# Moving the routing-weight normalisation and per-expert sums from the Vector engine to GpSimd, with the round-order tables re-laid out around it

A Trainium2 kernel in raw Bass, reviewed for correctness before it was run.

## The reference

~~~python
import jax, jax.numpy as jnp
from jax import lax
import numpy as np
D_MODEL = 1024
BATCH = 1
SEQ = 256
DEPTH = 1
SC_WIDTH = D_MODEL
CONV_K = 3
GMLP_WIDTH = D_MODEL
GMLP_GROUPS = 8
GMLP_GROUP_DIM = GMLP_WIDTH // GMLP_GROUPS
CHUNK = 128
N_EXPERTS = 32
TOP_K = 4
D_FF = D_MODEL
SWIGLU_LIMIT = 7.0
SWIGLU_ALPHA = 1.702
MOE_BLOCK = 256
NORM_EPS = 1e-6
D_IN = 3 * SC_WIDTH + 2 * GMLP_WIDTH + 2 * D_MODEL
kernel_name = "hybrid_conv_gmlp_moe_adaln_trunk"
def rms_norm(x, g):
    xf = x.astype(jnp.float32)
    y = xf * lax.rsqrt(jnp.mean(xf * xf, axis=-1, keepdims=True) + NORM_EPS)
    return (y * g.astype(jnp.float32)).astype(x.dtype)
def layer_norm(x, g):
    xf = x.astype(jnp.float32)
    mu = jnp.mean(xf, axis=-1, keepdims=True)
    xc = xf - mu
    var = jnp.mean(xc * xc, axis=-1, keepdims=True)
    return (xc * lax.rsqrt(var + NORM_EPS) * g.astype(jnp.float32)).astype(x.dtype)
def modulate(h, shift, scale):
    return h * (1 + scale) + shift
def causal_dwconv3(z, w):
    z1 = jnp.pad(z, ((0, 0), (1, 0), (0, 0)))[:, :-1]
    z2 = jnp.pad(z, ((0, 0), (2, 0), (0, 0)))[:, :-2]
    return w[0] * z2 + w[1] * z1 + w[2] * z
def chunked_spatial_gate(u, v, w_s, b_s):
    bsz, seq, _ = v.shape
    vc = v.reshape(bsz, seq // CHUNK, CHUNK, GMLP_GROUPS, GMLP_GROUP_DIM)
    mask = jnp.tril(jnp.ones((CHUNK, CHUNK), dtype=w_s.dtype))
    s = jnp.einsum("gts,bnsgc->bntgc", w_s * mask, vc) + b_s.T[:, :, None]
    return u * s.reshape(bsz, seq, GMLP_WIDTH)
def hybrid_mixer(h, w_in, conv_w, w_s, b_s, ln_v_g, w_out):
    z = h @ w_in
    o1 = SC_WIDTH
    o2 = 2 * SC_WIDTH
    o3 = 3 * SC_WIDTH
    o4 = o3 + GMLP_WIDTH
    o5 = o4 + GMLP_WIDTH
    o6 = o5 + D_MODEL
    sc_x, sc_b, sc_c = z[..., :o1], z[..., o1:o2], z[..., o2:o3]
    u, v = z[..., o3:o4], z[..., o4:o5]
    gate_a, gate_b = z[..., o5:o6], z[..., o6:]
    y_a = sc_b * causal_dwconv3(sc_c * sc_x, conv_w)
    u = jax.nn.gelu(u, approximate=False)
    v = layer_norm(jax.nn.gelu(v, approximate=False), ln_v_g)
    y_b = chunked_spatial_gate(u, v, w_s, b_s)
    m = jax.nn.sigmoid(gate_a) * y_a + jax.nn.sigmoid(gate_b) * y_b
    return m @ w_out
def moe_ffn(h, router_w, router_b, w_gu, b_gu, w_dn, b_dn):
    n_tok, d = h.shape
    logits = (h @ router_w + router_b).astype(jnp.float32)
    top_logit, top_e = lax.top_k(logits, TOP_K)
    top_w = jax.nn.softmax(top_logit, axis=-1)
    n_assign = n_tok * TOP_K
    flat_e = top_e.reshape(-1)
    order = jnp.argsort(flat_e)
    sorted_e = flat_e[order]
    sorted_tok = order // TOP_K
    sorted_w = top_w.reshape(-1)[order].astype(h.dtype)
    counts = jnp.bincount(flat_e, length=N_EXPERTS)
    padded = (counts + MOE_BLOCK - 1) // MOE_BLOCK * MOE_BLOCK
    pad_end = jnp.cumsum(padded)
    pad_start = pad_end - padded
    grp_start = jnp.cumsum(counts) - counts
    dest = pad_start[sorted_e] + (jnp.arange(n_assign) - grp_start[sorted_e])
    n_blocks = -(-n_assign // MOE_BLOCK) + N_EXPERTS
    row_tok = jnp.zeros((n_blocks * MOE_BLOCK,), jnp.int32).at[dest].set(sorted_tok)
    block_e = jnp.minimum(
        jnp.searchsorted(pad_end, jnp.arange(n_blocks) * MOE_BLOCK, side="right"), N_EXPERTS - 1)
    xb = h[row_tok].reshape(n_blocks, MOE_BLOCK, d)
    def expert_block(args):
        xs, e = args
        gu = xs @ w_gu[e] + b_gu[e]
        gate, up = gu[:, :D_FF], gu[:, D_FF:]
        gate = jnp.minimum(gate, SWIGLU_LIMIT)
        up = jnp.clip(up, -SWIGLU_LIMIT, SWIGLU_LIMIT)
        act = gate * jax.nn.sigmoid(SWIGLU_ALPHA * gate) * (up + 1)
        return act @ w_dn[e] + b_dn[e]
    yb = lax.map(expert_block, (xb, block_e)).reshape(-1, d)
    y_sorted = yb[dest] * sorted_w[:, None]
    return jax.ops.segment_sum(y_sorted, sorted_tok, num_segments=n_tok)
def setup_inputs(seed: int = 0) -> dict:
    key = jax.random.key(seed)
    ks = jax.random.split(key, 19)
    def nrm(k, shape, std):
        return jax.random.normal(k, shape, jnp.float32) * std
    return {
        "x": nrm(ks[0], (BATCH, SEQ, D_MODEL), 1.0),
        "c": nrm(ks[1], (BATCH, D_MODEL), 1.0),
        "w_ada": nrm(ks[2], (DEPTH, D_MODEL, 6 * D_MODEL), 0.5 * D_MODEL ** -0.5),
        "b_ada": nrm(ks[3], (DEPTH, 6 * D_MODEL), 0.1),
        "norm_mix_g": 1.0 + nrm(ks[4], (DEPTH, D_MODEL), 0.05),
        "w_in": nrm(ks[5], (DEPTH, D_MODEL, D_IN), D_MODEL ** -0.5),
        "conv_w": nrm(ks[6], (DEPTH, CONV_K, SC_WIDTH), CONV_K ** -0.5),
        "w_spatial": nrm(ks[7], (DEPTH, GMLP_GROUPS, CHUNK, CHUNK), CHUNK ** -0.5),
        "b_spatial": 1.0 + nrm(ks[8], (DEPTH, GMLP_GROUPS, CHUNK), 0.1),
        "ln_v_g": 1.0 + nrm(ks[9], (DEPTH, GMLP_WIDTH), 0.05),
        "w_out": nrm(ks[10], (DEPTH, D_MODEL, D_MODEL), D_MODEL ** -0.5),
        "norm_ffn_g": 1.0 + nrm(ks[11], (DEPTH, D_MODEL), 0.05),
        "router_w": nrm(ks[12], (DEPTH, D_MODEL, N_EXPERTS), D_MODEL ** -0.5),
        "router_b": nrm(ks[13], (DEPTH, N_EXPERTS), 0.01),
        "w_gate_up": nrm(ks[14], (DEPTH, N_EXPERTS, D_MODEL, 2 * D_FF), D_MODEL ** -0.5),
        "b_gate_up": nrm(ks[15], (DEPTH, N_EXPERTS, 2 * D_FF), 0.02),
        "w_down": nrm(ks[16], (DEPTH, N_EXPERTS, D_FF, D_MODEL), D_FF ** -0.5),
        "b_down": nrm(ks[17], (DEPTH, N_EXPERTS, D_MODEL), 0.02),
        "final_norm_g": 1.0 + nrm(ks[18], (D_MODEL,), 0.05),
    }
def reference(x, c, w_ada, b_ada, norm_mix_g, w_in, conv_w, w_spatial, b_spatial, ln_v_g,
              w_out, norm_ffn_g, router_w, router_b, w_gate_up, b_gate_up, w_down, b_down,
              final_norm_g):
    bsz, seq, d = x.shape
    cond = jax.nn.silu(c)
    for l in range(DEPTH):
        mod = (cond @ w_ada[l] + b_ada[l])[:, None, :]
        sh_m, sc_m, g_m, sh_f, sc_f, g_f = jnp.split(mod, 6, axis=-1)
        h = modulate(rms_norm(x, norm_mix_g[l]), sh_m, sc_m)
        x = x + g_m * hybrid_mixer(h, w_in[l], conv_w[l], w_spatial[l], b_spatial[l],
                                   ln_v_g[l], w_out[l])
        h = modulate(rms_norm(x, norm_ffn_g[l]), sh_f, sc_f)
        y = moe_ffn(h.reshape(-1, d), router_w[l], router_b[l], w_gate_up[l], b_gate_up[l],
                    w_down[l], b_down[l])
        x = x + g_f * y.reshape(bsz, seq, d)
    return rms_norm(x, final_norm_g)
_drawn_inputs = setup_inputs
def setup_inputs(seed=0):
    import zlib
    import numpy as np
    out = dict(_drawn_inputs(seed))
    spreads = {}
    factors = {'b_spatial': 3.601, 'ln_v_g': 6.097, 'router_b': 11.754, 'b_gate_up': 8.0, 'b_down': 8.0}
    for name, (base, spread) in spreads.items():
        noise = np.random.default_rng([zlib.crc32(name.encode()), seed]).standard_normal(out[name].shape)
        drawn = base * np.exp(spread * noise) if base else spread * noise
        out[name] = __import__('jax').numpy.asarray(drawn.astype(out[name].dtype))
    for name, factor in factors.items():
        out[name] = (out[name] * factor).astype(out[name].dtype)
    return out
~~~

## The kernel before

This version passed the check below.

Parts that the change does not touch are left out, as marked.

~~~python
import concourse.bass as bass
from concourse import mybir
from contextlib import ExitStack
def hybrid_trunk(nc, x_in, c_in, w_ada, b_ada, norm_mix_g, w_in, conv_w, w_spatial, b_spatial, ln_v_g,
                 w_out, norm_ffn_g, router_w, router_b, w_gate_up, b_gate_up, w_down, b_down,
                 final_norm_g, out):
    f32r = mybir.dt.float32r
    f32, i32, u32, bf16 = mybir.dt.float32, mybir.dt.int32, mybir.dt.uint32, mybir.dt.bfloat16
    ALU, ACT, AX = mybir.AluOpType, mybir.ActivationFunctionType, mybir.AxisListType
    ds = bass.ds
    P = 128
    DEPTH, D, D_IN = w_in.shape
    T = x_in.shape[1]
    E = router_w.shape[2]
    FF = w_down.shape[2]
    NG = w_spatial.shape[1]
    TOP_K = 4
    LIMIT, ALPHA, EPS = 7.0, 1.702, 1e-6
    TA = T // P
    KT = D // P
    HALF = 512
    NH = D // HALF
    CAP = 32
    MAXR = T // CAP
    NQ = P // CAP
    QC = D // NQ
    KQ = QC // P
    ALL_ROUNDS = T * TOP_K // CAP + E
    QW = HALF // P
    assert DEPTH == 1 and T == 2 * P and D == 2 * HALF and FF == D and NG == KT and E == 32
    SC_X, SC_B, SC_C, U_, V_, GATE_A, GATE_B = range(7)
    SECTIONS = [SC_C, SC_X, SC_B, GATE_A, U_, GATE_B]
    NS = len(SECTIONS)
    UW = KT * HALF
    RING = 3
    SLOTS = 12
    EARLY = 10
    SPLITS = 2
    WEIGHED_IN = [(0, V_), (0, SC_C), (0, GATE_A), (0, U_), (0, GATE_B), (1, SC_C), (1, SC_B), (1, GATE_A)]
    ADA_WEIGHED = {at: (1 + n // 4, n % 4) for n, at in enumerate(WEIGHED_IN)}
    HALVES_AFTER = {(0, SC_C): (0, 1, 2), (0, SC_B): (3, 4), (0, GATE_A): (5, 6), (1, SC_C): (7, 8), (1, SC_X): (9, 10),
                    (1, SC_B): (11, 12), (1, GATE_A): (13, 14), (1, GATE_B): (15,)}
    ADA_HALVES = 16
    ADA_SUMMED = {(0, GATE_B): 1, (1, U_): 2}
    BIAS_ADDED = {(1, SC_C): 1, (1, U_): 2}
# ... lines 46 to 50 left out
    PARTS = 2
    units[0:4 + NH] = [("ada", 0, 0), ("ada", 0, 1), ("in", V_, 0), ("ada", 0, 2), ("ada", 0, 3), ("in", V_, 1)]
    split_units = [n for n, u in enumerate(units) if u[0] != "ada"]
    V_PIECES = KT // PARTS
# ... lines 55 to 58 left out
    NU = len(units)
    ctx = ExitStack()
    with ctx:
        def sb(name, shape, dt=f32):
            return ctx.enter_context(nc.sbuf_tensor(name, shape, dt))
        def sem(name):
            return ctx.enter_context(nc.semaphore(name))
        with ExitStack() as early:
            def sb1(name, shape, dt=f32):
                return early.enter_context(nc.sbuf_tensor(name, shape, dt))
# ... lines 69 to 78 left out
        W = sb("W", [P, EARLY * UW])
# ... lines 80 to 84 left out
        HV = sb("HV", [P, TA, D])
        mod = sb("mod", [P, 3, HALF])
        EW = sb("EW", [P, 3 * HALF])
        b_gu = sb("b_gu", [P, HALF])
        ident = sb("ident", [P, P])
        iota = sb("iota", [P, CAP])
        pos = sb("pos", [P, TA, E])
        wts = sb("wts", [P, TA, E])
        cols = sb("cols", [P, 7 * KT])
        stat = sb("stat", [P, 64])
# ... lines 95 to 110 left out
        shm = late[:, 7 * P + 2 * E + KT:7 * P + 2 * E + 2 * KT]
        scm = late[:, 7 * P + 2 * E + 2 * KT:7 * P + 2 * E + 3 * KT]
        lng = late[:, 7 * P + 2 * E + 3 * KT:7 * P + 2 * E + 4 * KT]
        sig = late[:, 8 * P:8 * P + HALF]
        stmp = late[:, 8 * P + HALF:8 * P + 2 * HALF]
        junk = [tmp[:, D:2 * D], tmp[:, 2 * D:3 * D]]
        hf = tmp[:, D:3 * D].rearrange("p (k t) -> p k t", t=T)
        rows = EW[0:8 * KT, HALF:HALF + P]
        row_sum = stat[:, 58:59]
        gffn = EW[0:64, 2 * HALF:3 * HALF]
        gffn_all = EW[:, 2 * HALF:3 * HALF]
        gate = [sig, stmp]
        b_dn = EW[:, 0:HALF]
        part = EW[:, 2 * HALF:2 * HALF + T]
        wT = EW[:, 2 * HALF + T:2 * HALF + 2 * T]
        onehot = mod[:, 0, 0:8 * E].rearrange("p (n e) -> p n e", e=E)
        logits = mod[:, 0, 8 * E:10 * E].rearrange("p (a e) -> p a e", a=TA)
        mask = mod[:, 0, 10 * E:11 * E].bitcast(bf16).rearrange("p (a e) -> p a e", a=TA)
        top = mod[:, 0, 12 * E:12 * E + 16].rearrange("p (a j) -> p a j", a=TA)
        topi = mod[:, 0, 12 * E + 16:12 * E + 32].bitcast(u32).rearrange("p (a j) -> p a j", a=TA)
        topf = mod[:, 0, 12 * E + 32:12 * E + 48].rearrange("p (a j) -> p a j", a=TA)
        topw = mod[:, 0, 12 * E + 48:12 * E + 56].rearrange("p (a j) -> p a j", a=TA)
        negm = mod[:, 0, 12 * E + 56:12 * E + 58]
        esum = mod[:, 0, 12 * E + 58:12 * E + 60]
        shl = mod[:, 0, 12 * E + 64:13 * E + 64]
        over = mod[:, 0, 0:E * (MAXR - 1)].rearrange("p (e m) -> p e m", e=E)
        nover = mod[:, 0, E * (MAXR - 1):E * MAXR]
        FIXED = 2
        def order_row(i):
            return mod[:, 0, E * i:E * i + E] if i < 7 else mod[:, 0, E * (i + 1):E * (i + 2)]
        handicap, rank_at = mod[:, 1, 7 * E:8 * E], mod[:, 1, 8 * E:9 * E]
        key, key_turned, ahead, rank_row, hit_id, hit_more = [order_row(i) for i in range(6)]
        id_row, more_row, unit_row, upto, passed, hit_round, round_row = [order_row(6 + i) for i in range(7)]
        rank_col, id_col, more_col, owner, expert_col, place_rank = [stat[:, 51 + i:52 + i] for i in range(6)]
        rounds = mod[0:1, 1, 0:6 * E + 1].bitcast(i32)
        pcol = stat[:, 50:51]
        n_rounds = rounds[:, 0:E]
        freed = rounds[:, E:2 * E]
        total = rounds[:, 2 * E:2 * E + 1]
        expert_of = rounds[:, 3 * E:3 * E + ALL_ROUNDS + 1]
        expert_at = rounds[:, 5 * E + 1:6 * E + 1]
        UNITS = 6
        PLACE = ("spare", 2, 1, 8, 9, 0, 3, 4, 5, 6, 7, "trio")
        TURN = 2
        TURNS = (E - 2) // TURN
        USES = TURN * UNITS // SLOTS
# ... lines 157 to 166 left out
        def down_row(u, k):
            return unit_pair(u)[:, k // KQ, (k % KQ) * D:(k % KQ + 1) * D]
        def paired(v):
            return v.rearrange("p (c q) -> p q c", q=KQ)
        def halves(v):
            return v.rearrange("p (q c) -> p q c", q=KQ)
        work = trio[:, 1, :]
        S = work[:, 0:256].rearrange("p (a s) -> p a s", a=TA)
        Sw = work[:, 256:512].rearrange("p (a s) -> p a s", a=TA)
        gfq = work[:, 640:640 + QC]
        sel = work[:, 896:896 + P].rearrange("p (j s) -> p j s", j=4)
        hg = work[:, 1024:1024 + QC]
        hTg = work[:, 1280:1280 + QC].rearrange("p (q s) -> p q s", q=KQ)
        actT = work[:, 1536:1536 + QC].rearrange("p (q s) -> p q s", q=KQ)
        wts4 = work[:, 1536:1536 + TA * P].rearrange("p (a n) -> p a n", a=TA)
        SwT = work[:, 1792:1792 + T]
        yw = EW[:, HALF + QC:HALF + 2 * QC]
        gs, sg, ua = EW[:, 0:QC], EW[:, HALF:HALF + QC], EW[:, 2 * HALF:2 * HALF + QC]
        gfin = unit_pair(UNITS * (E - 2) + 2)[:, 0, 0:D]
        B = [ctx.enter_context(nc.psum_tensor(f"B{n}", [P, HALF], f32)) for n in range(8)]
        Yb = [B[0:NH], B[NH:2 * NH]]
        GU, Ub, Db, Xb = B[4], B[5], B[6], B[7]
        G = GU[:, 0:QC]
# ... lines 190 to 203 left out
        scale_ready = sem("scale_ready"); hT_dve = sem("hT_dve")
        wsT_done = sem("wsT_done"); wsT_ready = sem("wsT_ready")
        v_done = sem("v_done"); v_part = sem("v_part"); v_gelu = sem("v_gelu"); v_mu = sem("v_mu"); v_sq = sem("v_sq")
        v_var = sem("v_var"); v_std = sem("v_std"); v_ready = sem("v_ready")
        sec_done = sem("sec_done")
        sec_act = sem("sec_act")
        sec_dve = sem("sec_dve")
        sp_done = sem("sp_done"); sp_used = sem("sp_used"); m_sum = sem("m_sum"); mh_ready = sem("mh_ready"); m_ready = sem("m_ready")
        hh_ready = sem("hh_ready"); hl_ready = sem("hl_ready")
        mix_done = sem("mix_done"); gm_sb = sem("gm_sb")
        x2_ready = sem("x2_ready"); xs_ready = sem("xs_ready"); x2_sq = sem("x2_sq"); x2_var = sem("x2_var"); x2_std = sem("x2_std")
        fs_row = sem("fs_row"); fs_done = sem("fs_done"); fh_done = sem("fh_done")
        fhT_done = sem("fhT_done"); fhT_ready = sem("fhT_ready"); shl_done = sem("shl_done"); shl_ready = sem("shl_ready"); h2_ready = sem("h2_ready"); h2T_done = sem("h2T_done"); h2T_act = sem("h2T_act"); h2T_dve = sem("h2T_dve")
        part_done = sem("part_done"); part_ready = sem("part_ready"); lg_done = sem("lg_done")
        top_ready = sem("top_ready"); exp_done = sem("exp_done"); mask_ready = sem("mask_ready")
        wts_ready = sem("wts_ready"); rank_done = sem("rank_done"); wT_done = sem("wT_done")
        wT_ready = sem("wT_ready"); table_ready = sem("table_ready"); order_ready = sem("order_ready"); list_ready = sem("list_ready"); c_order = sem("c_order"); x_added = sem("x_added"); y_zero = sem("y_zero"); pos_moved = sem("pos_moved"); over_ready = sem("over_ready")
        yw_ready = sem("yw_ready"); spread_out = sem("spread_out"); c_eps = sem("c_eps"); gf_used = sem("gf_used")
        s_unit = [sem(f"s_unit{n}") for n in range(SLOTS)]; s_last = sem("s_last")
        s_ready = sem("s_ready"); sw_ready = sem("sw_ready"); sel_ready = sem("sel_ready")
        gathered = sem("gathered"); hg_ready = sem("hg_ready"); hTg_done = sem("hTg_done")
        hTg_ready = sem("hTg_ready"); gu_done = sem("gu_done"); gmin_ready = sem("gmin_ready")
        sig_ready = sem("sig_ready"); gs_ready = sem("gs_ready"); swT_done = sem("swT_done")
        swT_ready = sem("swT_ready"); clip_done = sem("clip_done")
        act_ready = sem("act_ready"); actT_done = sem("actT_done"); actT_ready = sem("actT_ready")
        down_done = sem("down_done"); released = sem("released")
        y_all = sem("y_all"); x3_sq = sem("x3_sq"); x3_var = sem("x3_var"); x3_std = sem("x3_std"); o_ready = sem("o_ready"); xg_ready = sem("xg_ready"); oa_ready = sem("oa_ready"); rst_ready = sem("rst_ready")
        ba = b_ada[0].rearrange("(i j n) -> j i n", i=3, j=4)
        ada_v = w_ada[0].rearrange("(q k p) n -> q p k n", k=2, p=P)
        in_v = w_in[0].rearrange("(k p) n -> p k n", p=P)
        out_v = w_out[0].rearrange("(k p) n -> p k n", p=P)
        gu_v = w_gate_up[0].rearrange("e (g p q) n -> e g p (q n)", p=P, q=KQ)
        dn_v = w_down[0].rearrange("e (h g p q) n -> e h p g (q n)", h=2, p=P, q=KQ)
        bgu_v = b_gate_up[0].rearrange("e (s g c) -> g e s c", s=2, g=NQ)
        SS, VAR, STD, RST = 0, 4, 6, 8
        VS, NMU, VSS, VVAR, VSTD, VRST = 10, 14, 16, 18, 20, 22
        SS2, VAR2, STD2, RST2 = 24, 30, 32, 34
        SS3, VAR3, STD3, RST3 = 36, 42, 44, 46
        WARM = 49
        EPS_AT = 48
# ... lines 244 to 249 left out
        ASIDE = (3, 4)
# ... lines 251 to 257 left out
        def tenant_of(n):
            return max((o for o in range(n) if o not in ASIDE and place(o) == place(n)), default=None)
        ada_half_at = [raw[:, 2 * UW:2 * UW + UW // 2], raw[:, 2 * UW + UW // 2:3 * UW], spare[:, UW // 2:UW]]
        def raw_slot(n):
# ... lines 262 to 288 left out
        def _(sp):
# ... lines 290 to 296 left out
            for n, (kind, s, h) in enumerate(units):
# ... lines 298 to 340 left out
                if n == split_units[6]:
                    sp.dma_start(bs_all, b_spatial[0].partition_broadcast(P)).then_inc(s_bs, 16)
                    for j in range(4):
                        sp.dma_start(mod[32 * j:32 * j + 32, 1:3, :], ba[j][1:3].partition_broadcast(32)).then_inc(s_bada_rest, 16)
                if n == split_units[10]:
                    gf = norm_ffn_g[0].rearrange("(j n) -> j n", j=NH)
# ... lines 347 to 404 left out
        def _(pool):
            done = [0]
            def one(ins, signal):
                ins.then_inc(pool_step, 1)
                done[0] += 1
                pool.wait_ge(pool_step, done[0])
                if signal is not None:
                    pool.nop().then_inc(signal, 1)
            G_ = nc.gpsimd
            one(G_.memset(ident[:, :], 0.0), None)
            one(G_.affine_select(out=ident[:, :], in_=ident[:, :], compare_op=ALU.not_equal, fill=1.0,
                                 base=0, pattern=[[-1, P]], channel_multiplier=1), c_ident)
            one(G_.iota(iota[:, :], pattern=[[1, CAP]], base=0, channel_multiplier=0,
                        allow_small_or_imprecise_dtypes=True), c_iota)
            one(G_.iota(pcol, pattern=[[1, 1]], base=0, channel_multiplier=1,
                        allow_small_or_imprecise_dtypes=True), c_pcol)
            one(G_.memset(stat[:, EPS_AT:EPS_AT + 1], EPS), c_eps)
            pool.wait_ge(s_ws, 16)
            one(G_.affine_select(out=ws_nat, in_=ws_nat, compare_op=ALU.is_ge, fill=0.0,
                                 base=0, pattern=[[0, NG], [-1, P]], channel_multiplier=1), ws_masked)
            one(G_.memset(below, 1.0), None)
            one(G_.affine_select(out=below, in_=below, compare_op=ALU.is_gt, fill=0.0,
                                 base=0, pattern=[[1, P]], channel_multiplier=-1), None)
            one(G_.memset(ones, 1.0), None)
            one(G_.memset(stack, 0.0), None)
            for j in range(4):
                v = stack[32 * j:32 * j + 32, :]
                one(G_.affine_select(out=v, in_=v, compare_op=ALU.not_equal, fill=1.0,
                                     base=0, pattern=[[-1, E]], channel_multiplier=1), c_late if j == 3 else None)
            pool.wait_ge(lg_done, 1)
            one(G_.memset(yw, 0.0), y_zero)
            one(G_.memset(SwT, 0.0), y_zero)
            one(G_.iota(handicap, pattern=[[-1, E]], base=0, channel_multiplier=0,
                        allow_small_or_imprecise_dtypes=True), None)
            for q in range(FIXED):
                one(G_.memset(handicap[:, q:q + 1], float(E * E * (FIXED - q))), None)
            one(G_.iota(rank_at[:, 0:FIXED], pattern=[[1, FIXED]], base=0, channel_multiplier=0,
                        allow_small_or_imprecise_dtypes=True), None)
            thirds = rank_at[:, FIXED:E].rearrange("p (g t) -> p t g", t=3)
            few = (E - FIXED) // 3
            MILD = 2
            for to, n, step, base in ((thirds[:, 0, 0:MILD], MILD, 1, FIXED + few - MILD), (thirds[:, 0, MILD:few], few - MILD, 1, FIXED),
                                      (thirds[:, 1, :], few, -1, E - 1), (thirds[:, 2, :], few, 1, FIXED + few)):
                one(G_.iota(to, pattern=[[step, n]], base=base, channel_multiplier=0,
                            allow_small_or_imprecise_dtypes=True), c_order if base == FIXED + few else None)
            pool.nop().then_inc(yw_ready, 1)
            pool.nop().then_inc(swT_ready, 1)
        @block.scalar
        def _(act):
            A = nc.scalar.activation
            act.dma_start(rows[4 * KT:5 * KT, :], c_in[0].rearrange("(k p) -> k p", p=P)).then_inc(s_rows, 16)
            act.dma_start(rows[0:KT, :], norm_mix_g[0].rearrange("(k p) -> k p", p=P)).then_inc(s_rows, 16)
            act.dma_start(rows[KT:4 * KT, :], conv_w[0].rearrange("j (k p) -> (j k) p", p=P)).then_inc(s_rows, 16)
            act.dma_start(rows[5 * KT:7 * KT, :], b_ada[0][0:2 * D].rearrange("(k p) -> k p", p=P)).then_inc(s_rows, 16)
            act.dma_start(rows[7 * KT:8 * KT, :], ln_v_g[0].rearrange("(k p) -> k p", p=P)).then_inc(s_rows, 16)
            act.wait_ge(cols_ready, 1)
            A(cT, cols[:, 4 * KT:5 * KT], ACT.Silu).then_inc(silu_done, 1)
            act.wait_ge(s_x, 16)
            for a in range(TA):
                A(junk[a], x_sb[:, a, :], ACT.Square, accum_out=stat[:, SS + a:SS + a + 1]).then_inc(x_sq, 1)
            act.wait_ge(x_var, 1)
            A(stat[:, STD:STD + TA], stat[:, VAR:VAR + TA], ACT.Sqrt).then_inc(x_std, 1)
            def split_high(j, cs=None):
                n = split_units[j]
                src = raw_slot(n).rearrange("p (k n) -> p k n", k=KT)
                for c in range(pieces[j]) if cs is None else cs:
                    if j < PARTS and c < pieces[j] // 2:
                        act.wait_ge(s_first[j], 16)
# ... lines 473 to 538 left out
            for h in range(NH):
                for q in range(4):
                    A(gate[h][32 * q:32 * q + 32, :], mod[32 * h:32 * h + 32, 1, :], ACT.Copy).then_inc(gm_sb, 1)
            A(stat[:, WARM:WARM + 1], stat[:, VVAR:VVAR + 1], ACT.Sqrt).then_inc(act_step, 1)
            for n in range(TA * NH):
# ... lines 544 to 559 left out
            for a in range(TA):
                A(topw[:, a, :], top[:, a, 0:TOP_K], ACT.Exp, bias=negm[:, a:a + 1],
                  accum_out=esum[:, a:a + 1]).then_inc(exp_done, 1)
            act.wait_ge(gathered, 1)
            A(halves(hg), paired(Db[:, 0:QC]), ACT.Copy).then_inc(hg_ready, 1)
            act.wait_ge(wT_done, 1)
            A(wT, B[7][:, 0:T], ACT.Copy).then_inc(wT_ready, 1)
            def one_round(n):
                act.wait_ge(gmin_ready, n + 1)
                A(sg, gs, ACT.Sigmoid, scale=ALPHA).then_inc(sig_ready, 1)
                act.wait_ge(gathered, n + 2)
                A(halves(hg), paired(Db[:, 0:QC]), ACT.Copy).then_inc(hg_ready, 1)
                act.wait_ge(actT_done, n + 1)
                A(actT, Xb[:, 0:QC].rearrange("p (q s) -> p q s", q=KQ), ACT.Copy).then_inc(actT_ready, 1)
                act.wait_ge(swT_done, n + 1)
                A(SwT, Ub[:, 0:T], ACT.Copy).then_inc(swT_ready, 1)
# ... lines 576 to 603 left out
        def _(dve):
            V = nc.vector
# ... lines 606 to 615 left out
            dve.wait_ge(c_ident, 1)
            V.tensor_reduce(row_sum, ident[:, 0:P:32], AX.X, ALU.add).then_inc(sums_ready, 1)
            dve.wait_ge(silu_done, 1)
            V.tensor_copy(cond, cT.unsqueeze(2).broadcast_to([P, KT, 32])).then_inc(cond_ready, 1)
            dve.wait_ge(x_sq, TA)
            V.tensor_scalar(stat[:, VAR:VAR + TA], stat[:, SS:SS + TA], 1.0 / D, EPS, ALU.mult, ALU.add).then_inc(x_var, 1)
            dve.wait_ge(x_std, 1)
            step(V.reciprocal(stat[:, RST:RST + TA], stat[:, STD:STD + TA]))
            for a in range(TA):
                V.tensor_scalar(HV[:, a, :], x_sb[:, a, :], stat[:, RST + a:RST + a + 1], None, ALU.mult).then_inc(xn_ready, 1)
            def add_bias(i):
                if i == 1:
                    dve.wait_ge(s_bada_rest, 64)
                dve.wait_ge(ada_summed, i)
                V.tensor_tensor(mod[:, i, :], B[7][:, :], mod[:, i, :], ALU.add).then_inc(mod_ready, 1)
            def split_low(j, cs=None):
                src = raw_slot(split_units[j]).rearrange("p (k n) -> p k n", k=KT)
                for c in range(pieces[j]) if cs is None else cs:
# ... lines 634 to 643 left out
            for side in range(PARTS):
                k0 = side * KT // PARTS
                ks = slice(k0, k0 + KT // PARTS)
                for g in range(2):
                    dve.wait_ge(ada_used, 2 * side + g + 1)
                    if side > 0:
                        dve.wait_ge(modT_done, g + 1)
                    V.tensor_copy(mod[:, g, :], first_bank(side, g)[:, :]).then_inc(part_row, 1)
                if side == PARTS - 1:
                    V.memset(cond[:, 0, :], 1.0).then_inc(ones_ready, 1)
# ... lines 654 to 667 left out
            def weigh(i, q):
# ... lines 669 to 671 left out
                for k in range(2):
                    w = ada_half_at[(c + k) % 3].rearrange("p (j n) -> p j n", j=4)
                    dve.wait_ge(s_ada[(c + k) % 3], 16 * ((c + k) // 3 + 1))
                    if q + k == 0:
                        V.tensor_scalar(weighed[:, :, :], w, cT[:, 0:1], None, ALU.mult).then_inc(ada_half, 1)
                    else:
                        V.scalar_tensor_tensor(weighed[:, :, :], w, cT[:, 2 * q + k:2 * q + k + 1], weighed[:, :, :], ALU.mult, ALU.add).then_inc(ada_half, 1)
                    dve.wait_ge(ada_half, c + k + 1)
                if q == 3:
                    dve.nop().then_inc(weighed_ready, 1)
            split_low(2)
            weigh(*ADA_WEIGHED[0, V_])
            split_low(3)
            dve.wait_ge(v_gelu, TA * NH)
            step(V.tensor_tensor(stat[:, NMU:NMU + TA], stat[:, VS:VS + 4:2], stat[:, VS + 1:VS + 4:2], ALU.add))
            V.tensor_scalar(stat[:, NMU:NMU + TA], stat[:, NMU:NMU + TA], -1.0 / D, None, ALU.mult).then_inc(v_mu, 1)
            dve.wait_ge(v_sq, TA)
            V.tensor_scalar(stat[:, VVAR:VVAR + TA], stat[:, VSS:VSS + TA], 1.0 / D, EPS, ALU.mult, ALU.add).then_inc(v_var, 1)
# ... lines 690 to 762 left out
            dve.wait_ge(mod_ready, 2)
            V.scalar_tensor_tensor(mod[0:64, 2, :], mod[0:64, 2, :], 1.0, gffn, ALU.add, ALU.mult).then_inc(fs_row, 1)
            dve.wait_ge(fs_row, 1)
            for g in range(NQ):
                V.tensor_copy(gfq[CAP * g:CAP * g + CAP, :], mod[64 + 32 * (g // 2):96 + 32 * (g // 2), 2, (g % 2) * QC:(g % 2) * QC + QC]).then_inc(gf_used, 1)
            dve.wait_ge(s_bdn, 16 * TA * NH)
            step(V.tensor_copy(gffn_all[0:2 * E, :], mod[2 * E:4 * E, 2, :]))
            step(V.tensor_tensor(b_dn[0:2 * E, :], b_dn[0:2 * E, :], gffn_all[0:2 * E, :], ALU.mult))
            V.tensor_tensor(b_dn[2 * E:4 * E, :], b_dn[2 * E:4 * E, :], mod[2 * E:4 * E, 2, :], ALU.mult).then_inc(gf_used, 1)
            for n in range(TA * NH):
                a, h = n % TA, n // TA
# ... lines 774 to 786 left out
            dve.wait_ge(x2_std, 1)
            step(V.reciprocal(stat[:, RST2:RST2 + TA], stat[:, STD2:STD2 + TA]))
            def h_norm(h, a):
                cs = slice(h * HALF, (h + 1) * HALF)
# ... lines 791 to 799 left out
            for a in range(TA):
                step(V.scalar_tensor_tensor(logits[:, a, :], B[6][:, T + a * E:T + (a + 1) * E], stat[:, RST2 + a:RST2 + a + 1],
                                            shl, ALU.mult, ALU.add))
            for a in range(TA):
                step(V.max(top[:, a, :], logits[:, a, :]))
            V.tensor_scalar(negm, top[:, :, 0], -1.0, None, ALU.mult).then_inc(top_ready, 1)
            for a in range(TA):
                step(V.max_index(topi[:, a, :], top[:, a, :], logits[:, a, :]))
            step(V.tensor_copy(topf, topi))
            oh = onehot.rearrange("p (a j) e -> p a j e", a=TA)
            for a in range(TA):
                step(V.tensor_tensor(oh[:, a], iota[:, 0:E].unsqueeze(1).broadcast_to([P, TOP_K, E]),
                                     topf[:, a, 0:TOP_K].unsqueeze(2).broadcast_to([P, TOP_K, E]), ALU.is_equal))
            for a in range(TA):
                V.tensor_reduce(mask[:, a, :], oh[:, a].rearrange("p j e -> p e j"), AX.X, ALU.max).then_inc(mask_ready, 1)
            h_norm(1, 1)
            dve.wait_ge(exp_done, TA)
            dve.wait_ge(mask_ready, TA)
            step(V.reciprocal(esum, esum))
            step(V.tensor_tensor(topw, topw, esum.unsqueeze(2).broadcast_to([P, TA, TOP_K]), ALU.mult))
            for a in range(TA):
                step(V.tensor_tensor(oh[:, a], oh[:, a], topw[:, a, :].unsqueeze(2).broadcast_to([P, TOP_K, E]), ALU.mult))
            dve.wait_ge(rank_done, 1)
            step(V.scalar_tensor_tensor(pos[:, :, :], ranks[:, 0:TA * E].rearrange("p (a e) -> p a e", a=TA), 1.0, mask, ALU.add, ALU.mult))
            step(V.tensor_scalar(pos[:, :, :], pos[:, :, :], -1.0, None, ALU.add))
            def select(e):
                for a in range(TA):
                    V.tensor_scalar(S[:, a, :].rearrange("p (g s) -> p g s", g=NQ), iota[:, :].unsqueeze(1).broadcast_to([P, NQ, CAP]),
                                    pos[:, a, ds(e, 1)], None, ALU.is_equal).then_inc(s_ready, 1)
            def select_weighted(e):
                for a in range(TA):
                    V.tensor_scalar(Sw[:, a, :].rearrange("p (g s) -> p g s", g=NQ), iota[:, :].unsqueeze(1).broadcast_to([P, NQ, CAP]),
                                    pos[:, a, ds(e, 1)], wts[:, a, ds(e, 1)], ALU.is_equal, ALU.mult).then_inc(sw_ready, 1)
            def select_bias(e):
                V.tensor_copy(sel, ident[:, :].rearrange("p (g e) -> p g e", g=NQ)[:, :, ds(e, 1)].broadcast_to([P, NQ, CAP])).then_inc(sel_ready, 1)
            dve.wait_ge(c_iota, 1)
            dve.wait_ge(c_ident, 1)
            select(0)
            for a in range(TA):
                V.tensor_reduce(wts[:, a, :], oh[:, a].rearrange("p j e -> p e j"), AX.X, ALU.add).then_inc(wts_ready, 1)
            dve.wait_ge(wts_ready, TA)
            V.tensor_copy(wts4.rearrange("p a (r e) -> p a r e", e=E), wts[:, :, :].unsqueeze(2).broadcast_to([P, TA, P // E, E])).then_inc(wts_ready, 1)
            step(V.scalar_tensor_tensor(over, ranks[:, TA * E:TA * E + E].unsqueeze(2).broadcast_to([P, E, MAXR - 1]), 1.0 / CAP,
                                        iota[:, 1:MAXR].unsqueeze(1).broadcast_to([P, E, MAXR - 1]), ALU.mult, ALU.is_gt))
            step(V.tensor_reduce(nover, over, AX.X, ALU.add))
            V.tensor_scalar(n_rounds[:, 0:FIXED], nover[0:1, 0:FIXED], 1.0, None, ALU.add).then_inc(table_ready, 1)
            select_weighted(0)
            select_bias(0)
            dve.wait_ge(sw_ready, TA)
            V.tensor_scalar(pos[:, :, 0:1], pos[:, :, 0:1], -float(CAP), None, ALU.add).then_inc(pos_moved, 1)
            dve.wait_ge(hTg_done, 1)
            V.tensor_copy(hTg, G[:, 0:QC].rearrange("p (q s) -> p q s", q=KQ)).then_inc(hTg_ready, 1)
            dve.wait_ge(c_order, 1)
            step(V.scalar_tensor_tensor(key, nover, float(E), handicap, ALU.mult, ALU.add))
            step(V.transpose(key_turned, key))
            step(V.tensor_scalar(ahead, key, key_turned[:, 0:1], 0.0, ALU.is_gt, ALU.add, accum_out=rank_col))
            step(V.transpose(key_turned, rank_at))
            step(V.transpose(rank_row, rank_col.broadcast_to([P, E])))
            step(V.scalar_tensor_tensor(hit_more, rank_row, key_turned[:, 0:1], nover, ALU.is_equal, ALU.mult, accum_out=more_col))
            step(V.scalar_tensor_tensor(hit_id, rank_row, key_turned[:, 0:1], iota[:, 0:E], ALU.is_equal, ALU.mult, accum_out=id_col))
            step(V.transpose(more_row, more_col.broadcast_to([P, E])))
            step(V.transpose(id_row, id_col.broadcast_to([P, E])))
            V.tensor_copy(expert_at, id_row[0:1, :]).then_inc(order_ready, 1)
            step(V.memset(unit_row, 1.0))
            step(V.tensor_tensor_scan(upto, unit_row, more_row, 0.0, ALU.add, ALU.add))
            V.tensor_scalar(freed, upto[0:1, :], float(UNITS), -float(UNITS), ALU.mult, ALU.add).then_inc(order_ready, 1)
            V.tensor_scalar(n_rounds[:, FIXED:E], more_row[0:1, FIXED:E], 1.0, None, ALU.add).then_inc(order_ready, 1)
            V.tensor_copy(total, upto[0:1, E - 1:E]).then_inc(table_ready, 1)
            dve.wait_ge(c_pcol, 1)
            step(V.tensor_scalar(passed, upto, pcol[:, 0:1], 0.0, ALU.is_le, ALU.add, accum_out=owner))
            step(V.scalar_tensor_tensor(hit_round, iota[:, 0:E], owner, id_row, ALU.is_equal, ALU.mult, accum_out=expert_col))
            step(V.transpose(round_row, expert_col.broadcast_to([P, E])))
            for n in range(0, ALL_ROUNDS + 1, E):
                k = min(E, ALL_ROUNDS + 1 - n)
                V.tensor_copy(expert_of[:, n:n + k], round_row[n:n + 1, 0:k]).then_inc(list_ready, 1)
            dve.wait_ge(list_ready, 3)
            def one_round(n):
                e = dve.value_load(expert_of[0:1, ds(n + 1, 1)], min_val=0, max_val=E - 1)
                dve.wait_ge(gathered, n + 1)
                dve.wait_ge(pos_moved, n + 1)
                select(e)
                dve.wait_ge(gu_done, n + 1)
                V.tensor_scalar(halves(gs), paired(GU[:, 0:QC]), LIMIT, None, ALU.min).then_inc(gmin_ready, 1)
                V.tensor_scalar(halves(ua), paired(GU[:, QC:2 * QC]), LIMIT, -LIMIT, ALU.min, ALU.max).then_inc(clip_done, 1)
                dve.wait_ge(sig_ready, n + 1)
                V.tensor_tensor(gs, gs, sg, ALU.mult).then_inc(gs_ready, 1)
                dve.wait_ge(gs_ready, n + 1)
                dve.wait_ge(clip_done, n + 1)
                V.scalar_tensor_tensor(ua, ua, 1.0, gs, ALU.add, ALU.mult).then_inc(act_ready, 1)
                dve.wait_ge(hTg_done, n + 2)
                V.tensor_copy(hTg, G[:, 0:QC].rearrange("p (q s) -> p q s", q=KQ)).then_inc(hTg_ready, 1)
                dve.wait_ge(swT_done, n + 1)
                select_weighted(e)
                select_bias(e)
                dve.wait_ge(sw_ready, TA * n + 2 * TA)
                V.tensor_scalar(pos[:, :, ds(e, 1)], pos[:, :, ds(e, 1)], -float(CAP), None, ALU.add).then_inc(pos_moved, 1)
                dve.wait_ge(down_done, n + 1)
                V.tensor_tensor(yw, Db[:, 0:QC], gfq, ALU.mult).then_inc(yw_ready, 1)
            dve.wait_ge(table_ready, 2)
            n_all = dve.value_load(total, min_val=E, max_val=ALL_ROUNDS)
# ... lines 900 to 908 left out
            def inverse(a):
                dve.wait_ge(x3_std, a + 1)
                V.reciprocal(stat[:, RST3 + a:RST3 + a + 1], stat[:, STD3 + a:STD3 + a + 1]).then_inc(rst_ready, 1)
                dve.wait_ge(rst_ready, a + 1)
            def output(a, h):
# ... lines 914 to 923 left out
        def _(pe):
            M = nc.tensor.matmul
            WARM_FIRST, WARM_SPLIT, WARM_RANK = 40, 8, 16
            TR = nc.tensor.transpose
# ... lines 928 to 1076 left out
            def spread(dst, i, j, signal):
                rows_ = slice(32 * j, 32 * j + 32)
                M(dst[:, :], ident[rows_, 32 * j:32 * j + 1].broadcast_to([32, P]), mod[rows_, i, :], start=True, stop=True).then_inc(signal, 1)
            def turn_x(h, a):
                for q in range(QW):
# ... lines 1082 to 1144 left out
            t.then_inc(x_added, 1)
            pe.wait_ge(mask_ready, TA)
            pe.wait_ge(h2_ready, TA)
            M(ranks[:, 0:E], below, mask[:, 0, :], start=True, stop=True)
            M(ranks[:, E:2 * E], below, mask[:, 1, :], start=True, stop=False)
            M(ranks[:, E:2 * E], ones, mask[:, 0, :], start=False, stop=True)
            M(ranks[:, 2 * E:3 * E], ones, mask[:, 0, :], start=True, stop=False)
            M(ranks[:, 2 * E:3 * E], ones, mask[:, 1, :], start=False, stop=True).then_inc(rank_done, 1)
            def gather():
                for a in range(TA):
# ... lines 1155 to 1169 left out
            gather()
            pe.wait_ge(wts_ready, TA + 1)
            for a in range(TA):
                t = TR(B[7][:, a * P:(a + 1) * P], wts4[:, a, :], ident[:, :])
            t.then_inc(wT_done, 1)
            pe.wait_ge(hg_ready, 1)
            pe.wait_ge(table_ready, 1)
# ... lines 1177 to 1222 left out
            def one_round(r, turns, split):
                n = pe.snap(rnd, min_val=0, max_val=ALL_ROUNDS)
                u0 = UNITS * r
                pe.wait_ge(sel_ready, n + 1)
                pe.wait_ge(hTg_ready, n + 1)
                bias()
                stream(GU, hTg, gate_up_row, u0, turns, False).then_inc(gu_done, 1)
                pe.wait_ge(yw_ready, n + 1)
                pe.wait_ge(s_ready, TA * n + 2 * TA)
                gather()
                pe.wait_ge(gu_done, n + 1)
                pe.nop().then_inc(released, 1)
                wait_outputs(n)
                scatter(n)
# ... lines 1237 to 1239 left out
                turn(G, hg, hTg_done)
                pe.wait_ge(sw_ready, TA * n + TA)
                pe.wait_ge(swT_ready, n + 1)
                for a in range(TA):
                    t = TR(Ub[:, a * P:(a + 1) * P], Sw[:, a, :], ident[:, :])
                t.then_inc(swT_done, 1)
                pe.wait_ge(actT_ready, n + 1)
                stream(Db[:, 0:QC], actT, down_row, u0 + NQ, turns, True, split).then_inc(down_done, 1)
                pe.wait_ge(down_done, n + 1)
                pe.nop().then_inc(released, 1)
                pe.reg_add(rnd, rnd, 1)
            def expert(e, r, turns, split=False):
# ... lines 1252 to 1261 left out
            pe.wait_ge(swT_ready, n + 1)
            pe.wait_ge(hTg_ready, n + 1)
            wait_outputs(n)
            scatter(n, last=True)
_INS = ["x", "c", "w_ada", "b_ada", "norm_mix_g", "w_in", "conv_w", "w_spatial", "b_spatial", "ln_v_g",
        "w_out", "norm_ffn_g", "router_w", "router_b", "w_gate_up", "b_gate_up", "w_down", "b_down",
        "final_norm_g"]
def kernel(**inputs):
# ... lines 1270 to 1275 left out
    for name in _INS:
        a = _np.ascontiguousarray(inputs[name])
        arrays[f"in_{name}_dram"] = a
        args.append(nc.dram_tensor(f"in_{name}_dram", a.shape, _mybir.dt.from_np(a.dtype), kind="ExternalInput").ap())
    shape = tuple(inputs["x"].shape)
    args.append(nc.dram_tensor("out_0_dram", shape, _mybir.dt.float32, kind="ExternalOutput").ap())
# ... lines 1282 to 1285 left out
~~~

## The change

The Vector engine is the busy engine between the router logits and the first expert round, so the top-k weight work leaves it. The Vector engine keeps the reciprocal of `esum` and signals `esum_ready`. GpSimd then scales `topw`, weights the one-hot rows, adds the four slots pairwise through `pairs`, and writes `wts` and `wts4`. Meanwhile the Vector engine goes straight on to positions, overflow counts and the expert order. `over` and `nover` move to other columns of `mod`, and `select_weighted(0)` moves later, behind `wts_ready`.

~~~diff
--- before.py
+++ after.py
@@ -122,8 +122,9 @@
         gate = [sig, stmp]
         b_dn = EW[:, 0:HALF]
         part = EW[:, 2 * HALF:2 * HALF + T]
         wT = EW[:, 2 * HALF + T:2 * HALF + 2 * T]
+        pairs = mod[:, 2, 0:4 * E].rearrange("p (a j e) -> p a j e", a=TA, j=2)
         onehot = mod[:, 0, 0:8 * E].rearrange("p (n e) -> p n e", e=E)
         logits = mod[:, 0, 8 * E:10 * E].rearrange("p (a e) -> p a e", a=TA)
         mask = mod[:, 0, 10 * E:11 * E].bitcast(bf16).rearrange("p (a e) -> p a e", a=TA)
         top = mod[:, 0, 12 * E:12 * E + 16].rearrange("p (a j) -> p a j", a=TA)
@@ -132,10 +133,10 @@
         topw = mod[:, 0, 12 * E + 48:12 * E + 56].rearrange("p (a j) -> p a j", a=TA)
         negm = mod[:, 0, 12 * E + 56:12 * E + 58]
         esum = mod[:, 0, 12 * E + 58:12 * E + 60]
         shl = mod[:, 0, 12 * E + 64:13 * E + 64]
-        over = mod[:, 0, 0:E * (MAXR - 1)].rearrange("p (e m) -> p e m", e=E)
-        nover = mod[:, 0, E * (MAXR - 1):E * MAXR]
+        over = mod[:, 1, 9 * E:(8 + MAXR) * E].rearrange("p (e m) -> p e m", e=E)
+        nover = mod[:, 0, 14 * E:15 * E]
         FIXED = 2
         def order_row(i):
             return mod[:, 0, E * i:E * i + E] if i < 7 else mod[:, 0, E * (i + 1):E * (i + 2)]
         handicap, rank_at = mod[:, 1, 7 * E:8 * E], mod[:, 1, 8 * E:9 * E]
@@ -215,9 +216,9 @@
         fs_row = sem("fs_row"); fs_done = sem("fs_done"); fh_done = sem("fh_done")
         fhT_done = sem("fhT_done"); fhT_ready = sem("fhT_ready"); shl_done = sem("shl_done"); shl_ready = sem("shl_ready"); h2_ready = sem("h2_ready"); h2T_done = sem("h2T_done"); h2T_act = sem("h2T_act"); h2T_dve = sem("h2T_dve")
         part_done = sem("part_done"); part_ready = sem("part_ready"); lg_done = sem("lg_done")
         top_ready = sem("top_ready"); exp_done = sem("exp_done"); mask_ready = sem("mask_ready")
-        wts_ready = sem("wts_ready"); rank_done = sem("rank_done"); wT_done = sem("wT_done")
+        wts_ready = sem("wts_ready"); esum_ready = sem("esum_ready"); rank_done = sem("rank_done"); wT_done = sem("wT_done")
         wT_ready = sem("wT_ready"); table_ready = sem("table_ready"); order_ready = sem("order_ready"); list_ready = sem("list_ready"); c_order = sem("c_order"); x_added = sem("x_added"); y_zero = sem("y_zero"); pos_moved = sem("pos_moved"); over_ready = sem("over_ready")
         yw_ready = sem("yw_ready"); spread_out = sem("spread_out"); c_eps = sem("c_eps"); gf_used = sem("gf_used")
         s_unit = [sem(f"s_unit{n}") for n in range(SLOTS)]; s_last = sem("s_last")
         s_ready = sem("s_ready"); sw_ready = sem("sw_ready"); sel_ready = sem("sel_ready")
@@ -448,8 +449,20 @@
                 one(G_.iota(to, pattern=[[step, n]], base=base, channel_multiplier=0,
                             allow_small_or_imprecise_dtypes=True), c_order if base == FIXED + few else None)
             pool.nop().then_inc(yw_ready, 1)
             pool.nop().then_inc(swT_ready, 1)
+            pool.wait_ge(esum_ready, 1)
+            pool.wait_ge(mask_ready, TA)
+            one(G_.tensor_tensor(topw, topw, esum.unsqueeze(2).broadcast_to([P, TA, TOP_K]), ALU.mult), None)
+            per_expert = onehot.rearrange("p (a j) e -> p a j e", a=TA)
+            for a in range(TA):
+                one(G_.tensor_tensor(per_expert[:, a], per_expert[:, a], topw[:, a, :].unsqueeze(2).broadcast_to([P, TOP_K, E]), ALU.mult), None)
+            for a in range(TA):
+                one(G_.tensor_tensor(pairs[:, a], per_expert[:, a, 0:2], per_expert[:, a, 2:4], ALU.add), None)
+            one(G_.tensor_tensor(wts[:, :, :], pairs[:, :, 0], pairs[:, :, 1], ALU.add), None)
+            pool.nop().then_inc(wts_ready, 1)
+            pool.nop().then_inc(wts_ready, 1)
+            one(G_.tensor_copy(wts4.rearrange("p a (r e) -> p a r e", e=E), wts[:, :, :].unsqueeze(2).broadcast_to([P, TA, P // E, E])), wts_ready)
         @block.scalar
         def _(act):
             A = nc.scalar.activation
             act.dma_start(rows[4 * KT:5 * KT, :], c_in[0].rearrange("(k p) -> k p", p=P)).then_inc(s_rows, 16)
@@ -811,15 +824,12 @@
                 step(V.tensor_tensor(oh[:, a], iota[:, 0:E].unsqueeze(1).broadcast_to([P, TOP_K, E]),
                                      topf[:, a, 0:TOP_K].unsqueeze(2).broadcast_to([P, TOP_K, E]), ALU.is_equal))
             for a in range(TA):
                 V.tensor_reduce(mask[:, a, :], oh[:, a].rearrange("p j e -> p e j"), AX.X, ALU.max).then_inc(mask_ready, 1)
+            dve.wait_ge(exp_done, TA)
+            V.reciprocal(esum, esum).then_inc(esum_ready, 1)
             h_norm(1, 1)
-            dve.wait_ge(exp_done, TA)
             dve.wait_ge(mask_ready, TA)
-            step(V.reciprocal(esum, esum))
-            step(V.tensor_tensor(topw, topw, esum.unsqueeze(2).broadcast_to([P, TA, TOP_K]), ALU.mult))
-            for a in range(TA):
-                step(V.tensor_tensor(oh[:, a], oh[:, a], topw[:, a, :].unsqueeze(2).broadcast_to([P, TOP_K, E]), ALU.mult))
             dve.wait_ge(rank_done, 1)
             step(V.scalar_tensor_tensor(pos[:, :, :], ranks[:, 0:TA * E].rearrange("p (a e) -> p a e", a=TA), 1.0, mask, ALU.add, ALU.mult))
             step(V.tensor_scalar(pos[:, :, :], pos[:, :, :], -1.0, None, ALU.add))
             def select(e):
@@ -834,26 +844,19 @@
                 V.tensor_copy(sel, ident[:, :].rearrange("p (g e) -> p g e", g=NQ)[:, :, ds(e, 1)].broadcast_to([P, NQ, CAP])).then_inc(sel_ready, 1)
             dve.wait_ge(c_iota, 1)
             dve.wait_ge(c_ident, 1)
             select(0)
-            for a in range(TA):
-                V.tensor_reduce(wts[:, a, :], oh[:, a].rearrange("p j e -> p e j"), AX.X, ALU.add).then_inc(wts_ready, 1)
-            dve.wait_ge(wts_ready, TA)
-            V.tensor_copy(wts4.rearrange("p a (r e) -> p a r e", e=E), wts[:, :, :].unsqueeze(2).broadcast_to([P, TA, P // E, E])).then_inc(wts_ready, 1)
             step(V.scalar_tensor_tensor(over, ranks[:, TA * E:TA * E + E].unsqueeze(2).broadcast_to([P, E, MAXR - 1]), 1.0 / CAP,
                                         iota[:, 1:MAXR].unsqueeze(1).broadcast_to([P, E, MAXR - 1]), ALU.mult, ALU.is_gt))
             step(V.tensor_reduce(nover, over, AX.X, ALU.add))
             V.tensor_scalar(n_rounds[:, 0:FIXED], nover[0:1, 0:FIXED], 1.0, None, ALU.add).then_inc(table_ready, 1)
-            select_weighted(0)
             select_bias(0)
-            dve.wait_ge(sw_ready, TA)
-            V.tensor_scalar(pos[:, :, 0:1], pos[:, :, 0:1], -float(CAP), None, ALU.add).then_inc(pos_moved, 1)
-            dve.wait_ge(hTg_done, 1)
-            V.tensor_copy(hTg, G[:, 0:QC].rearrange("p (q s) -> p q s", q=KQ)).then_inc(hTg_ready, 1)
             dve.wait_ge(c_order, 1)
             step(V.scalar_tensor_tensor(key, nover, float(E), handicap, ALU.mult, ALU.add))
             step(V.transpose(key_turned, key))
             step(V.tensor_scalar(ahead, key, key_turned[:, 0:1], 0.0, ALU.is_gt, ALU.add, accum_out=rank_col))
+            dve.wait_ge(hTg_done, 1)
+            V.tensor_copy(hTg, G[:, 0:QC].rearrange("p (q s) -> p q s", q=KQ)).then_inc(hTg_ready, 1)
             step(V.transpose(key_turned, rank_at))
             step(V.transpose(rank_row, rank_col.broadcast_to([P, E])))
             step(V.scalar_tensor_tensor(hit_more, rank_row, key_turned[:, 0:1], nover, ALU.is_equal, ALU.mult, accum_out=more_col))
             step(V.scalar_tensor_tensor(hit_id, rank_row, key_turned[:, 0:1], iota[:, 0:E], ALU.is_equal, ALU.mult, accum_out=id_col))
@@ -862,8 +865,12 @@
             V.tensor_copy(expert_at, id_row[0:1, :]).then_inc(order_ready, 1)
             step(V.memset(unit_row, 1.0))
             step(V.tensor_tensor_scan(upto, unit_row, more_row, 0.0, ALU.add, ALU.add))
             V.tensor_scalar(freed, upto[0:1, :], float(UNITS), -float(UNITS), ALU.mult, ALU.add).then_inc(order_ready, 1)
+            dve.wait_ge(wts_ready, TA)
+            select_weighted(0)
+            dve.wait_ge(sw_ready, TA)
+            V.tensor_scalar(pos[:, :, 0:1], pos[:, :, 0:1], -float(CAP), None, ALU.add).then_inc(pos_moved, 1)
             V.tensor_scalar(n_rounds[:, FIXED:E], more_row[0:1, FIXED:E], 1.0, None, ALU.add).then_inc(order_ready, 1)
             V.tensor_copy(total, upto[0:1, E - 1:E]).then_inc(table_ready, 1)
             dve.wait_ge(c_pcol, 1)
             step(V.tensor_scalar(passed, upto, pcol[:, 0:1], 0.0, ALU.is_le, ALU.add, accum_out=owner))
~~~

## The check

The check is the build for the chip, then a run in the instruction-level simulator with its race detector on. The run must end, and the outputs must be finite and agree with the reference within bounds. The ways it can end:

A. it passes
B. a data race: two accesses to the same memory (SBUF, PSUM or DRAM) that nothing orders, a PSUM bank conflict among them
C. a semaphore race: a wait that different increments can meet, or an increment or clear that is not ordered with a wait and can change what the wait sees
D. deadlock or hang: instructions wait on each other for ever, whether the build finds the cycle, the simulator stops, or the run times out
E. NaN or inf turns up in an output or on the way
F. wrong values: finite, but they differ from the reference by more than the check allows
G. a read of memory that was never written or still holds another tile's data, or an access out of bounds
H. the build refuses the kernel: no space, an operand or instruction that the hardware rules do not allow, or a check of the builder such as low-precision accumulation
I. the chip stops the program with an error

## The review, before the run

The main risk is that two engines now work in `mod[:, 0, :]` at once. The layout, with E = 32 and MAXR = 8:

- `onehot` is columns 0:256, and GpSimd's `per_expert` is a view of it.
- `key`, `key_turned`, `ahead`, `rank_row`, `hit_id`, `hit_more` and `id_row` are `order_row(0..6)`, columns 0:224. All of them lie inside `onehot`.
- `topw` is 432:440 and `esum` is 442:444, both inside `round_row` (416:448).
- `nover` is now 448:480, the old `shl`. The Vector engine last reads `shl` in the stepped `logits` instructions, so this is safe.
- `over` is now `mod[:, 1, 288:512]`, 224 columns. It is clear of `rounds` (0:193), `handicap` and `rank_at` (224:288).

**Onehot against the order rows.** GpSimd's chain starts after `pool.wait_ge(esum_ready, 1)` and `pool.wait_ge(mask_ready, TA)`. It reads and writes `per_expert[:, a]` in place, then reads it again for `pairs`. Its only outgoing signals are the three `wts_ready` increments at the end.

The Vector engine, after `esum_ready`, runs `h_norm(1, 1)`, the `rank_done` wait, `pos`, `select(0)`, `over`, `nover` and `select_bias(0)`. It then does `dve.wait_ge(c_order, 1)` and writes `key` (0:32), `key_turned` (32:64) and `ahead` (64:96).

`c_order` comes from the last iota of `rank_at`, which GpSimd issues before the weight chain, so it says nothing about `per_expert`. `rank_done` comes from the PE, which at that point has waited on `mask_ready` and `h2_ready`, not on GpSimd's weights. No other wait between them covers GpSimd's weight chain.

The first wait that covers GpSimd's chain is `dve.wait_ge(hTg_done, 1)`. The PE waits `pe.wait_ge(wts_ready, TA + 1)` before the work that leads to `hTg_done`. That wait stands after `ahead`. It protects `rank_row`, `hit_more`, `hit_id`, `id_row` and the second write of `key_turned`, but not the first three rows. The direct `dve.wait_ge(wts_ready, TA)` is later still.

So columns 0:96, which hold slots 0 to 2 of token half a = 0, are written by the Vector engine with nothing ordering them against GpSimd's multiply and adds. The Trainium skill's "Trainium Architecture — The Big Picture" says the engines run in parallel and synchronise only through semaphores. GpSimd may well finish first in time, which would leave the numbers right. A detector that follows semaphores still reports the pair. The old code had all these accesses on the Vector engine, separated by `step` and `wts_ready`.

**Other buffers.**
- `topw` and `esum`: the Exp writes reach GpSimd through `exp_done` and then `esum_ready`. `round_row` overwrites them after the `wts_ready` wait. Safe.
- `pairs`, `mod[:, 2, 0:128]`: its visible Vector readers (`gfq`, `gffn_all` and `b_dn` among them) precede `mask_ready`, and no later use is visible. Probably safe.
- `wts4` shares columns with `actT`. ACT writes `actT` only after `actT_done`, which follows the PE transposes of `wts4`. Safe.
- `upto` over `mask`: the PE's reads are covered by `rank_done`, and GpSimd never reads `mask`.

**Counts.**
- `wts_ready` reaches 2 after `wts` completes, because `one` waits on `pool_step`, and 3 after `wts4`. The Vector engine wants 2 and the PE 3. All increments come from one engine.
- `sw_ready`, `pos_moved`, `order_ready` and `table_ready` keep their totals.

**Deadlock.** The visible PE waits between `gather()` and `hTg_done` need `wts_ready` 3, `hg_ready` 1 and `table_ready` 1. None of these needs the moved `select_weighted(0)`. GpSimd's own waits are met before the Vector engine blocks. Part of the PE prologue is not shown.

**Numerics and legality.** The four-slot sum is done pairwise, and at most one slot per expert is non-zero. All GpSimd operands are in SBUF, with at most four dimensions.

Least trusted: `key`, `key_turned` and `ahead` written behind only `c_order`.

A 4%, B 88%, C 1%, D 2%, E 0.5%, F 2.5%, G 1%, H 0.9%, I 0.1%

Forecast: B.

## The result

The version failed with a data race.

~~~text
RaceCondition: Single-core race (core 0)
WRITE(mod) without proper synchronization with prior op READ(mod) which is Pool instruction #33, but this WRITE is only synchronized with Pool instructions through #29.
Prior Instruction I-567 :  PL TensorTensor wait:S[pool_step]>=27 out=[dt.float32@mod_set+1024:[[1536, 128], [1, 64]]] in=[dt.float32@mod_set:[[1536, 128], [1, 64]], dt.float32@mod_set+64:[[1536, 128], [1, 64]]] op=AluOpType.add  update:S[pool_step]++1
Current Instruction I-1324 : DVE TensorScalarPtr wait:S[c_order]>=1 out=[dt.float32@mod_set:[[1536, 128], [1, 32]]] in=[dt.float32@mod_set+448:[[1536, 128], [1, 32]], 32, dt.float32@mod_set+736:[[1536, 128], [1, 32]]] op0=AluOpType.mult reverse0=False op1=AluOpType.add reverse1=False apply_transpose=False is_tensor_scalar_addr=False is_scalar_tensor_tensor=True is_tensor_tensor_scan=False negate_second_output=False  update:S[dve_step]++1
~~~

## The repair

A later version passed the same check. Against the failing version:

~~~diff
--- before.py
+++ after.py
@@ -132,19 +132,19 @@
         topf = mod[:, 0, 12 * E + 32:12 * E + 48].rearrange("p (a j) -> p a j", a=TA)
         topw = mod[:, 0, 12 * E + 48:12 * E + 56].rearrange("p (a j) -> p a j", a=TA)
         negm = mod[:, 0, 12 * E + 56:12 * E + 58]
         esum = mod[:, 0, 12 * E + 58:12 * E + 60]
         shl = mod[:, 0, 12 * E + 64:13 * E + 64]
         over = mod[:, 1, 9 * E:(8 + MAXR) * E].rearrange("p (e m) -> p e m", e=E)
         nover = mod[:, 0, 14 * E:15 * E]
         FIXED = 2
         def order_row(i):
-            return mod[:, 0, E * i:E * i + E] if i < 7 else mod[:, 0, E * (i + 1):E * (i + 2)]
+            return mod[:, 2, E * (i + 4):E * (i + 5)] if i < 7 else mod[:, 0, E * (i + 1):E * (i + 2)]
         handicap, rank_at = mod[:, 1, 7 * E:8 * E], mod[:, 1, 8 * E:9 * E]
         key, key_turned, ahead, rank_row, hit_id, hit_more = [order_row(i) for i in range(6)]
         id_row, more_row, unit_row, upto, passed, hit_round, round_row = [order_row(6 + i) for i in range(7)]
         rank_col, id_col, more_col, owner, expert_col, place_rank = [stat[:, 51 + i:52 + i] for i in range(6)]
         rounds = mod[0:1, 1, 0:6 * E + 1].bitcast(i32)
         pcol = stat[:, 50:51]
         n_rounds = rounds[:, 0:E]
         freed = rounds[:, E:2 * E]
         total = rounds[:, 2 * E:2 * E + 1]
~~~

## Why

The fault is one overlap of addresses with no semaphore behind it. `onehot` is `mod[:, 0, 0:8 * E]`, columns 0:256, and `per_expert` is a view of it. In the failing version `order_row(i)` for `i < 7` is `mod[:, 0, E * i:E * i + E]`, columns 0:224, so seven order rows lie inside `onehot`. Before the change this was safe: the Vector engine used `onehot` itself and finished with it before writing `key`. The change moved `over` and `nover` out of those columns but left the seven rows there, while the last users of `onehot` moved to GpSimd.

The message names both sides. The prior instruction reads `mod` at 0:64 and 64:128 and writes 64 columns from 1024, which are `mod[:, 2, 0:64]`. That is `pairs[:, a] = per_expert[:, a, 0:2] + per_expert[:, a, 2:4]` for a = 0. Its wait agrees: 24 calls of `one` run up to the last `rank_at` iota, then `topw` is 25 and the two `per_expert` products are 26 and 27, so this add waits on `pool_step` at 27.

The current instruction writes columns 0:32, reads 448 (`nover`) and 736 (`handicap`, 512 + 224), and multiplies by 32. It is the line that writes `key`.

The one wait printed with it is `dve.wait_ge(c_order, 1)`. That increment follows step 24, ahead of the whole weight chain. The tool's gap from #29 to #33 is four, which fits `topw`, two products and the first `pairs` add, if the tool counts only these instructions.

By the same reasoning `key_turned` and `ahead`, at 32:64 and 64:96, are also written before any wait that covers GpSimd's weight chain. The products of a = 0 write columns 0:128, so they are unordered against these writes too. The tool printed the one pair, so no run shows those reports.

The next wait on another engine, `dve.wait_ge(hTg_done, 1)`, comes after `ahead`. `dve.wait_ge(wts_ready, TA)` comes later still.

The repair changes one line: `return mod[:, 2, E * (i + 4):E * (i + 5)] if i < 7 ...`. The seven rows now occupy `mod[:, 2, 128:352]`. They start where `pairs` (0:128) ends, and they no longer meet `onehot`. GpSimd's weight chain and the Vector engine's writes of these seven rows then touch different bytes, so they need no order between them. This is a cure, not a silencing of the check: no byte of the seven rows is shared with `onehot` or `pairs` any more.

The rows with i of 7 and above stay in `mod[:, 0, 256:448]`. The last of them, `round_row` (416:448), overlies `topw` and `esum`, but it is written after the `wts_ready` wait, so it needed no move. The other printed lines of the repair are context.

Another repair would move `dve.wait_ge(wts_ready, TA)` to before the line that writes `key`, at the cost of stalling the Vector engine (not run). Two points stay open: whether the failing schedule would have given wrong numbers, and what the left-out code does with the new columns. The pass of the repaired version supports their being free.

## On a chip

It could do harm on a chip: if the Vector engine wrote `key`, `key_turned` and `ahead` early, the weights of slots 0 to 2 of the first token half could be spoiled, and GpSimd's product could equally overwrite `key` or `key_turned` and spoil the round order. This rests on the code and on the Trainium skill's "Trainium Architecture — The Big Picture", which says that engines run in parallel and synchronise only through semaphores. Whether the timing of a real run would meet that order is not shown.

## The review in hindsight

The review was right, and it named the very pair the tool reported. The deciding step was to list the columns of each view in `mod[:, 0, :]` and then ask what each wait covers: "`c_order` comes from the last iota of `rank_at`, which GpSimd issues before the weight chain, so it says nothing about `per_expert`." The tool's "only synchronized with Pool instructions through #29" says the same.

It also separated the three rows written before `hTg_done` from those written after it, which kept the claim narrow. Its remark that GpSimd "may well finish first in time" kept it from forecasting wrong values. The message, which calls the read the prior operation, gives no sign of a wrong value.

## What to carry to other kernels

When work moves from one engine to another, list every buffer it touches together with all other views over the same columns. Overlays that were safe because one engine did both jobs in order, with waits between them, now need a semaphore or separate bytes. For each later writer, find the increment its wait rests on and check that it fires only after the last moved read or write of those bytes has completed: here `c_order` came four Pool steps before the reported read. Moving some of the overlaid views, as was done for `over` and `nover`, does not cover the rest.
